# A change to a kernel

A Trainium2 kernel in raw Bass. Each change is traced through the code before it is run; then its result is given, and at the end why.

## The inputs

From the reference program:

~~~python
D_MODEL = 1024
BATCH = 1
SEQ = 1024
DEPTH = 1
DEC_BATCH = 8
DEC_SEQ = 4
PAST_LEN = 8192
PAGE_SIZE = 128
S5_WIDTH = D_MODEL // 4
S5_GROUP = 16
S5_GROUPS = S5_WIDTH // S5_GROUP
S5_STATE = 64
S5_DT_MIN = 1e-3
S5_DT_MAX = 1e-1
RW_WIDTH = D_MODEL // 2
RW_HEAD = 64
RW_HEADS = RW_WIDTH // RW_HEAD
RW_DECAY_LORA = 32
RW_AAA_LORA = 32
RW_GATE_LORA = 64
RW_COLS = 3 * RW_WIDTH + RW_DECAY_LORA + RW_AAA_LORA + RW_GATE_LORA
RW_SPLITS = (RW_WIDTH, 2 * RW_WIDTH, 3 * RW_WIDTH, 3 * RW_WIDTH + RW_DECAY_LORA,
             3 * RW_WIDTH + RW_DECAY_LORA + RW_AAA_LORA)
RW_GN_EPS = 1e-5 * RW_HEAD
HG_WIDTH = D_MODEL // 4
HG_HEAD = 64
HG_HEADS = HG_WIDTH // HG_HEAD
HG_CHUNK = 16
HG_GATE_FLOOR = 1e-30
N_BRANCH = 3
IN_COLS = S5_WIDTH + RW_COLS + 4 * HG_WIDTH + N_BRANCH * D_MODEL
D_FF = 256 * ((8 * D_MODEL // 3 + 255) // 256)
CONV_W = 3
RMS_EPS = 1e-6
F32 = jnp.float32
kernel_name = 'hybrid_s5_rwkv7_hgrn2_convffn_step'
~~~

The reference program's inputs, by name, type and shape:

~~~text
x_prompt: float32 [1, 1024, 1024]
x_sample: float32 [8, 4, 1024]
c_prompt: float32 [1, 1024]
c_sample: float32 [8, 1024]
state_s5: float32 [1, 8, 16, 64, 2]
state_rwkv_shift: float32 [1, 8, 1664]
state_rwkv: float32 [1, 8, 8, 64, 64]
state_hgrn: float32 [1, 8, 4, 64, 64]
state_ffn_conv: float32 [1, 8, 2, 5632]
w_ada: float32 [1, 1024, 6144]
b_ada: float32 [1, 6144]
g_mix: float32 [1, 1024]
g_ffn: float32 [1, 1024]
w_in: float32 [1, 1024, 6016]
s5_lambda_re: float32 [1, 16, 64]
s5_lambda_im: float32 [1, 16, 64]
s5_log_dt: float32 [1, 16]
s5_b_re: float32 [1, 16, 64, 16]
s5_b_im: float32 [1, 16, 64, 16]
s5_c_re: float32 [1, 16, 16, 64]
s5_c_im: float32 [1, 16, 16, 64]
s5_d: float32 [1, 256]
s5_w_glu: float32 [1, 256, 256]
s5_b_glu: float32 [1, 256]
rw_mu: float32 [1, 1664]
rw_w0: float32 [1, 512]
rw_w2: float32 [1, 32, 512]
rw_a0: float32 [1, 512]
rw_a2: float32 [1, 32, 512]
rw_g2: float32 [1, 64, 512]
rw_k_k: float32 [1, 512]
rw_k_a: float32 [1, 512]
rw_r_k: float32 [1, 8, 64]
rw_ln_w: float32 [1, 512]
rw_ln_b: float32 [1, 512]
hg_lb: float32 [1, 256]
hg_norm: float32 [1, 256]
w_lift_a: float32 [1, 256, 1024]
w_lift_b: float32 [1, 512, 1024]
w_lift_c: float32 [1, 256, 1024]
w_out: float32 [1, 1024, 1024]
w_up: float32 [1, 1024, 5632]
conv_w: float32 [1, 3, 5632]
conv_b: float32 [1, 5632]
w_down: float32 [1, 2816, 1024]
final_g: float32 [1024]
~~~

## The kernel

This version passes the check below. Parts that the changes do not touch are left out, as marked.

~~~python
import math
from contextlib import ExitStack
import concourse.bass as bass
from concourse import mybir
F32 = mybir.dt.float32
BF16 = mybir.dt.bfloat16
ALU = mybir.AluOpType
ACT = mybir.ActivationFunctionType
MUL, ADD, SUB, MAX = ALU.mult, ALU.add, ALU.subtract, ALU.max
P = 128
D = 1024
KT = D // P
# ... lines 13 to 79 left out
def trunk(nc, I, O):
# ... lines 81 to 83 left out
    with ctx:
# ... lines 85 to 92 left out
        ident = sb("ident", [P, P])
# ... lines 94 to 123 left out
        ps = ctx.enter_context(nc.psum_tensor("ps", [P, 8, 512], F32))
        pb = [ps[:, i, :] for i in range(8)]
# ... lines 126 to 130 left out
        def par(name, j=0, n=1, lo=0, hi=P):
            for t, rows in enumerate(ROWS):
                at = 0
                for nm, k in rows:
                    if nm == name:
                        return PAR[lo:hi, t, at + j:at + j + n]
# ... lines 137 to 239 left out
        index = {(k, c): i for i, (k, c, _) in enumerate(chunks)}
        signals = [0]
        for _, _, n in chunks:
# ... lines 243 to 278 left out
        def freed_by(i):
            k, c, _ = chunks[i]
# ... lines 281 to 289 left out
        for i, (k, c, _) in enumerate(chunks):
# ... lines 291 to 432 left out
        def down_t1(half, k0, k1):
            homes_ = (carve(21056, 2 * HT), carve(22640, HT), Yf[:, 7392:7392 + 2 * HT]), (carve(24220, 6 * HT),)
            for (lo, hi), home in zip(T1_PARTS[half], homes_[half]):
                if lo <= k0 and k1 <= hi:
                    return tiles(home)[:, k0 - lo:k1 - lo, :]
# ... lines 438 to 475 left out
        def _(sp):
# ... lines 477 to 486 left out
            def weights(i):
                k, c, _ = chunks[i]
# ... lines 489 to 542 left out
            for lo, hi, nm in ((0, 32, "rw_w2"), (32, 64, "rw_a2"), (64, 128, "rw_g2")):
                sp.dma_start(Lw[lo:hi, :], I[nm][0]).then_inc(sem("mixer_in"), 16)
# ... lines 545 to 575 left out
            for i in range(index[("out", 1)], len(chunks)):
                k, c, _ = chunks[i]
# ... lines 578 to 613 left out
        def _(pool):
# ... lines 615 to 620 left out
            for m in (ident[:], sel[:], cs32):
                step(pool.memset(m, 0.0))
            step(pool.affine_select(out=ident[:], in_=ident[:], compare_op=ALU.not_equal, fill=1.0, base=0,
# ... lines 624 to 751 left out
                    sub_set(n, 7)
                    w_step(S124[0][0], S124[0][1], AE[0], ADD)
                    w_step(S124[0][2], AE[1], S124[0][1], SUB)
                    pool.wait_ge(sem("gemm_done"), product(E - 1, 5))
                    w_step(S124[1][0], S124[1][1], AO[0], ADD)
                    fourth_input(4, E - 1, 6)
                    pool.wait_ge(sem("gemm_done"), product(E - 1, 7))
                    w_step(S124[1][2], AO[1], S124[1][1], SUB)
                pool.wait_ge(sem("gemm_done"), sub_product(n, 6, SUB_ORDER[-1]))
                if E == HALVES[1][0]:
                    for q in range(2):
                        pool.wait_ge(sem(f"x_put{q}"), 64)
                sub_set(n, 4)
                if E + 2 in (HALVES[0][1], HALVES[1][1]):
                    half = (HALVES[0][1], HALVES[1][1]).index(E + 2)
                    K, i = down_k(half), index[("down", (HALVES[half][0], 0))]
                    pool.wait_ge(sem(f"w_in{i % 2}"), loads[i])
                    pool.wait_ge(sem("gemm_done"), sub_product(n, 7, SUB_ORDER[-1]))
                    S1, S2, S4 = down_s(half, 0)
                    D11, D12, D21, D22 = down_blocks(half, 0)
                    d_step(half, 1, S1, D21, D22, ADD)
                    for k in range(K):
                        d_step(half, 2 + k, down_t1(half, k, k + 1), down_in(half, 0, 1, k, k + 1), down_in(half, 0, 0, k, k + 1), SUB)
                    pool.wait_ge(sem("gemm_done"), flat_product(E, 5))
                    d_step(half, 2 + K, S2, S1, D11, SUB)
                    d_step(half, 3 + K, D21, D11, D21, SUB)
                    if half:
                        pool.wait_ge(sem("gemm_done"), flat_product(E, 3))
                    d_step(half, 4 + K, S4, D12, S2, SUB)
                    if half:
                        continue
                    i = index[("up", E + 2)]
                    AE, AO = blocks(E + 2), blocks(E + 3)
                    pool.wait_ge(sem(f"w_in{i % 2}"), loads[i])
                    w_step(AE[2], AE[0], AE[2], SUB)
                    w_step(AO[2], AO[0], AO[2], SUB)
                    pool.wait_ge(sem("gemm_done"), down_product(0, 3, 2))
                    for A, S2 in zip((AE, AO), second_sums(n + 1)):
                        w_step(S2, A[3], A[2], SUB)
                    sub_set(n + 1, 6)
                    sub_set(n + 1, 7)
                    S2E, S2O = second_sums(n + 1)
                    w_step(S124[0][0], S2E, AE[0], ADD)
                    pool.wait_ge(sem("res_ev"), down_ev(0, 3, 7))
                    w_step(S124[0][2], AE[1], S2E, SUB)
                    w_step(S124[1][0], S2O, AO[0], ADD)
                    w_step(S124[1][2], AO[1], S2O, SUB)
                    continue
                i = index[("up", E + 2)]
                AE, AO = blocks(E + 2), blocks(E + 3)
                pool.wait_ge(sem(f"w_in{i % 2}"), loads[i])
                pool.wait_ge(sem("gemm_done"), sub_product(n, 7, SUB_ORDER[-1]))
                w_step(AE[2], AE[0], AE[2], SUB)
                w_step(AO[2], AO[0], AO[2], SUB)
                w_step(S124[0][1], AE[3], AE[2], SUB)
                w_step(S124[1][1], AO[3], AO[2], SUB)
                sub_set(n + 1, 6)
                pool.wait_ge(sem("gemm_done"), sub_product(n, 4, SUB_ORDER[-1]))
                sub_set(n + 1, 7)
                w_step(S124[0][0], S124[0][1], AE[0], ADD)
                pool.wait_ge(sem("gemm_done"), flat_product(E, 3))
                w_step(S124[0][2], AE[1], S124[0][1], SUB)
                pool.wait_ge(sem("gemm_done"), flat_product(O_, 5))
                w_step(S124[1][0], S124[1][1], AO[0], ADD)
                pool.wait_ge(sem("gemm_done"), flat_product(O_, 3))
                w_step(S124[1][2], AO[1], S124[1][1], SUB)
        @block.tensor
        def _(pe):
            readers = {}
            last_read = {}
            def take(*banks):
                for b in banks:
                    if b in last_read:
                        pe.wait_ge(sem(last_read[b][0]), last_read[b][1])
            def give(name, *banks):
                readers[name] = readers.get(name, 0) + 1
                for b in banks:
                    last_read[b] = (name, readers[name])
            def mm(out, lhsT, rhs, start=True, stop=True):
                return nc.tensor.matmul(out, lhsT, rhs, start=start, stop=stop, skip_group_check=True)
# ... lines 832 to 837 stand in the diff
                    b = ring[0] % 6
                    ring[0] += 1
                    take(b)
                    for k in range(nk):
                        m = mm(pb[b][:, 0:GW], w[:, k, c0:c0 + P], rhs(k)[:, gcol(g)], k == 0, k == nk - 1)
                    m.then_inc(sem("gemm_done"), 1)
                    give(reader, b)
            def arrived(i):
                pe.wait_ge(sem(arrival(i)), loads[i])
            def gates_part(c, n, k0, k1, b=None):
                b = 6 + n % 2 if b is None else b
                if k0 == 0:
                    arrived(index[("gate", c)])
                    take(b)
                w8 = wslot(index[("gate", c)], 0, 8, P * gate_tiles(c)[1])
                for k in range(k0, k1):
                    m = mm(pb[b][:, 0:GW], w8[:, k, P * (n // G):P * (n // G + 1)], hT[:, k, gcol(n % G)],
                           k == 0, k == KT - 1)
                if k1 == KT:
                    m.then_inc(sem("gemm_done"), 1)
                    give("gate_ev", b)
            pe.wait_ge(sem("consts_ready"), 2)
            pe.wait_ge(sem("c_in"), 32)
            for k in range(KT):
                m = turn(pb[7][:, NSEQ * k:NSEQ * (k + 1)], crow[0:NSEQ, P * k:P * (k + 1)])
            m.then_inc(sem("rows_turned"), 1)
            give("cs_ready", 7)
            def turn_x(*tiles):
                for i in tiles:
                    n = xrows(i)
                    pe.wait_ge(sem(f"x_in{i // 4 if i < 8 else 1}"), 64 if i < 4 else 80)
                    for half in range(2):
                        b = 2 * (i % 3) + half
                        take(b)
                        for q in range(4):
                            k = 4 * half + q
                            m = turn(pb[b][:, P * q:P * q + n], xrow(i)[:, P * k:P * (k + 1)])
                        m.then_inc(sem("x_turned"), 1)
                        give("x_ev", b)
            def ada_rows(c, b):
                i = index[("ada", c)]
                arrived(i)
                w = wslot(i, 0, 8, 512)
                take(b)
                for h in range(2):
                    for q in range(4):
                        m = mm(pb[b][32 * q:32 * q + 32, :], (cs32 if c < 8 else cs32b)[:, 4 * h + q, :], w[:, 4 * h + q, :], h == 0, h == 1)
                m.then_inc(sem("gemm_done"), 1)
                give("ada_ev", b)
            def ada_cols(c, b):
                pe.wait_ge(sem("ada_ev"), c + 1)
                row = adaT[:, c % 2, :] if c < 4 else adaT2[:, c % 2, :] if c < 8 else adaT3
                at = 4 * c if c < 4 else 0
                if c >= 4:
                    take(b)
                for q in range(4):
                    t = at + q
                    m = mm(pb[b][:, NSEQ * t:NSEQ * (t + 1)], row[:, P * q:P * (q + 1)], sel[:, :])
                m.then_inc(sem("ada_done"), 1)
                if c >= 4:
                    give("mod_rest", b)
            pe.wait_ge(sem("cs_ready"), 1)
            turn_x(0, 1, 2, 3, 4)
            ada_rows(0, 6)
            turn_x(5, 6, 7)
            ada_rows(1, 7)
            turn_x(8)
            pe.wait_ge(sem("consts_ready"), 4)
            take(4, 5)
            pe.wait_ge(sem("small_in"), 16 * N_SMALL)
            for t in range(3):
                m = turn(pb[4][:, P * t:P * (t + 1)], rows[:, t, :])
            m.then_inc(sem("rows_turned"), 1)
            give("par_ready", 4)
            for k in range(RT):
                turn(pb[5][:, NS * k:NS * (k + 1)], shrow[0:NS, P * k:P * (k + 1)])
            for ri in range(2):
                for j in range(NJ):
                    m = turn(pb[5][:, 128 + NS * (NJ * ri + j):128 + NS * (NJ * ri + j + 1)],
                             s5row[0:NS, 256 * j + ri:256 * (j + 1):2])
# ... lines 918 to 983 left out
            for q in range(4):
                m = rep4(7, slice(2 * q, 2 * q + 2), ident[:, 32 * q:32 * q + 32], par("s5_d", 0, 2))
# ... lines 986 to 1152 left out
            for j in range(4):
# ... lines 1154 to 1169 left out
                def gates(lo, hi):
                    for n in range(lo // KT, (hi - 1) // KT + 1):
                        gates_part(4 + 2 * j + n // 6, n % 6, max(lo - KT * n, 0), min(hi - KT * n, KT))
# ... lines 1173 to 1209 left out
                def values_b(bt):
                    take(0, 1)
                    for kind, src in ((0, Vp), (1, Bp)):
                        for c, par_, i, hp, sd in both(bt):
                            m = mm(pb[par_][sd, col64(4 * kind + i)], src[hp, c, :], idS[hp, :])
                    m.then_inc(sem("tk_done"), 1)
                    give("tk_ev", 0, 1)
                def x_turned(bt, b):
                    take(b, b + 1)
                    for c, par_, i, hp, sd in both(bt):
                        m = mm(pb[b + par_][hp, col64(i)], X[sd, pos(c), :], idS[sd, :])
                    m.then_inc(sem("tk_done"), 1)
                    give("tk_ev", b, b + 1)
                gates(0, 3)
                pe.wait_ge(sem("pads_ready"), 4 * j + 2)
                with_a_r(Bp, 0, 2)
                gates(3, 6)
                pe.wait_ge(sem("pads_ready"), 4 * j + 3)
                take(0, 1)
                for bt in range(2):
                    for c, par_, i, hp, sd in both(bt):
                        m = mm(pb[par_][sd, col64(c // 2)], Kp[hp, c, :], idS[hp, :])
                m.then_inc(sem("tk_done"), 1)
                give("tk_ev", 0, 1)
                gates(6, 8)
                with_a_r(Bp, 1, 4)
                gates(8, 11)
                pe.wait_ge(sem("la_ev"), 5 * j + 1)
                x_turned(0, 0)
                gates(11, 14)
                x_turned(1, 2)
                gates(14, 16)
                with_a_r(Kp, 0, 4)
                gates(16, 19)
                pe.wait_ge(sem("pads_ready"), 4 * j + 4)
                values_b(0)
                gates(19, 22)
                with_a_r(Kp, 1, 2)
                gates(22, 24)
                values_b(1)
                take(4, 5)
                for bt in range(2):
                    for c, par_, i, hp, sd in both(bt):
                        m = mm(pb[4 + bt][hp, col64(4 * par_ + i)], ARp[hp, c, 0, :], idS[hp, :])
                m.then_inc(sem("tk_done"), 1)
                give("tk_ev", 4, 5)
                def yy(l, s):
                    pe.wait_ge(sem("lt_ready"), level_at(j, l, s))
                    if l > 1:
                        pe.wait_ge(sem("zx_ev"), 8 * j + 2 * (l - 2) + s + 1)
                    take(2 * s, 2 * s + 1)
                    for c, par_, i, hp, sd in both(s):
                        m = mm(pb[2 * s + par_][hp, col64(i)], LT[sd, lane(c), :], X[sd, pos(c), :])
                    m.then_inc(sem("yy_done"), 1)
                    give("yy_ev", 2 * s, 2 * s + 1)
                def zt_ready(l, s):
                    pe.wait_ge(sem("yy_ev"), level_at(j, l, s))
                    if l == 1:
                        pe.wait_ge(sem("tk_ev"), 6 * j + 2 + s)
                    else:
                        pe.wait_ge(sem("zt_ev"), level_at(j, l - 1, s))
                def zx(l, s):
                    zt_ready(l, s)
                    take(2 * s, 2 * s + 1)
                    for c, par_, i, hp, sd in both(s):
                        m = mm(pb[2 * s + par_][sd, col64(4 + i)], XT[hp, lane(c), :], Yb[hp, lane(c), :])
                    m.then_inc(sem("zx_done"), 1)
                    give("zx_ev", 2 * s, 2 * s + 1)
                def xt_turned(l, s):
                    pe.wait_ge(sem("zx_ev"), 8 * j + 2 * (l - 1) + s + 1)
                    take(4, 5)
                    for c, par_, i, hp, sd in both(s):
                        m = mm(pb[4 + par_][hp, col64(4 * s + i)], X[sd, pos(c), :], idS[sd, :])
                    m.then_inc(sem("zt_done"), 1)
                    give("zt_ev", 4, 5)
                def zt(l, s):
                    zt_ready(l, s)
                    take(4 + s)
                    for c, par_, i, hp, sd in both(s):
                        m = mm(pb[4 + s][hp, col64(4 * par_ + i)], Yb[hp, lane(c), :], XT[hp, lane(c), :])
# ... lines 1290 to 1300 stand in the diff
                m.then_inc(sem("wy_done"), 1)
                give("wy_ev", 6, 7)
                for l in range(1, last):
                    for s in range(2):
                        zx(l, s)
                        k = 3 * KT + 3 * (2 * (l - 1) + s)
                        gates(k, k + 3)
                        yy(l + 1, s)
                        xt_turned(l, s)
                gates(48, 52)
                zt(last, 0)
                zt(last, 1)
                pe.wait_ge(sem("cs_ready"), 2)
                ada_rows(8 + j, 7)
                pe.wait_ge(sem("tk_ev"), 6 * (j + 1))
                for s in range(2):
                    pe.wait_ge(sem("zt_ev"), level_at(j, last, s))
                    if s == 0:
                        take(0, 1)
                    for c, par_, i, hp, sd in both(s):
                        m = mm(pb[par_][sd, col64(c // 2)], XT[hp, lane(c), :], LTm[hp, lane(c), :])
                    if s:
                        m.then_inc(sem("wy_done"), 1)
                        give("wy_ev", 0, 1)
                    else:
                        take(2, 3)
                        pe.wait_ge(sem("wy_ev"), 2 * j + 1)
                    for c, par_, i, hp, sd in both(s):
                        m = mm(pb[2 + par_][sd, col64(c // 2)], XT[hp, lane(c), :], W0[hp, pos(c), :])
                m.then_inc(sem("wy_done"), 1)
                give("u0_ev", 2, 3)
                take(4, 5)
                for s in range(2):
                    for c, par_, i, hp, sd in both(s):
                        mm(pb[4 + par_][hp, col64(c // 2)], Kt_[sd, pos(c), :], vb(c, 0)[sd, :], c < 2, False)
                pe.wait_ge(sem("wy_ev"), 2 * (j + 1))
                take(0, 1)
                gates(52, 54)
                for s in range(2):
                    for c, par_, i, hp, sd in both(s):
                        m = mm(pb[par_][hp, col64(c // 2)], YT[sd, pos(c), :], vb(c, 1)[sd, :])
                m.then_inc(sem("gm_done"), 1)
                give("gm_ev", 0, 1)
                pe.wait_ge(sem("u0_ev"), j + 1)
                for s in range(2):
                    for c, par_, i, hp, sd in both(s):
                        m = mm(pb[4 + par_][hp, col64(c // 2)], vb(c, 1)[sd, :], U0[sd, pos(c), :], False, False)
                m.then_inc(sem("gm_done"), 1)
                readers["s_ready"] = 16 * j + 15
                give("s_ready", 4, 5)
                def quads(c):
                    for x in (c, c + 1):
                        for hh in range(2):
                            yield x, x % 2, half_of(hh), side(x, hh)
                def y_part(c):
                    for x, par_, hp, sd in quads(c):
                        mm(pb[2 + par_][hp, col64(x // 2)], vb(x, 0)[sd, :], KA[sd, lane(x), 1, :], c == 0, False)
                    for x, par_, hp, sd in quads(c):
                        m = mm(pb[2 + par_][hp, col64(x // 2)], U0[sd, pos(x), :], LA[sd, lane(x), 1, :], False, False)
                    return m
                def ar_part(s):
                    for c, par_, i, hp, sd in both(s):
                        m = mm(pb[par_][hp, col64(c // 2)], YT[sd, pos(c), :], LA[sd, lane(c), 1, :])
                    return m
                def y_carried(c):
                    return heads(lambda hp: mm(pb[2 + c % 2][hp, col64(c // 2)], Sb[hp, c - 1, :], ARp[hp, c, 1, :], False, True))
                gt1 = pb[1][:, 320:320 + P].rearrange("p (a t) -> p a t", a=2)
                take(2, 3)
                for c in range(0, 8, 2):
# ... lines 1370 to 1375 stand in the diff
                    heads(lambda hp: mm(pb[4 + par_][hp, col64(i)], Gm[hp, pos(c), :], Sb[hp, c - 1, :], False, True))\
                        .then_inc(sem("ds_done"), 1)
                    if c == 1:
                        y_part(8)
                        y_part(10)
                    elif c == 2:
                        y_part(12)
                        y_part(14).then_inc(sem("y_part"), 1)
                    elif c == 3:
                        take(0, 1)
                        ar_part(0)
                    elif c == 4:
                        ar_part(1).then_inc(sem("gm_done"), 1)
                        readers["ar_ready"] = 4 * j + 3
                        give("ar_ready", 0, 1)
                    elif c == 5:
                        ada_cols(8 + j, 7)
                    elif c < 9:
                        gates(48 + c, 49 + c if c < 8 else 58)
                    else:
                        if c == 9:
                            pe.wait_ge(sem("y_part"), j + 1)
                            pe.wait_ge(sem("ar_ready"), 4 * (j + 1))
                        y_carried(2 * c - 17)
                        y_carried(2 * c - 16)
                    if c == 9:
                        take(0)
                        for x, src in enumerate((Vp, Bp, Kp)):
                            m = heads(lambda hp: mm(pb[0][hp, 64 * x:64 * x + 64], src[hp, 16, :], idS[hp, :]))
                        m.then_inc(sem("dec_done"), 1)
                        give("dec_copied", 0)
                    elif c == 10 or c == 11:
                        if c == 10:
                            take(1)
                        x, src = c - 10, (Bp, Kp)[c - 10]
                        heads(lambda hp: mm(pb[1][hp, P * x:P * (x + 1)], src[hp, 16, :],
                                            ARp[hp, 16, :, :].rearrange("p a b -> p (a b)")))
                        if c == 11:
                            heads(lambda hp: mm(pb[1][hp, 2 * P:2 * P + 64], ARp[hp, 16, 0, :], Bp[hp, 16, :]))\
                                .then_inc(sem("dec_done"), 1)
                            give("dec_made", 1)
                    elif c > 11:
                        for n in range(2 * c - 24, 2 * c - 22):
                            ts_ = slice(LS * n, LS * (n + 1))
                            m = heads(lambda hp: mm(gt1[hp, :, ts_], Sin[hp, n, :], ARp[hp, 16, :, ts_]))
                        if c == 15:
                            m.then_inc(sem("dec_done"), 1)
                            give("dec_made", 1)
                y_carried(15).then_inc(sem("ry_done"), 1)
                give("ry_ev", 2, 3)
                gates(58, 60)
                pe.wait_ge(sem("dec_made"), 4 * j + 1)
                take(5)
                heads(lambda hp: mm(pb[5][hp, 0:64], dLT[hp, :], dX[hp, :])).then_inc(sem("dec_done"), 1)
                give("dec_copied", 5)
                gates(60, 62)
                pe.wait_ge(sem("dec_made"), 4 * j + 2)
                take(0)
                def dg(hp):
                    mm(pb[0][hp, 0:64], GTs[hp, 0, :], idS[hp, :], True, False)
                    return mm(pb[0][hp, 0:64], dLK[hp, 1, 0, :], dT[hp, 0, :], False, True)
                heads(dg).then_inc(sem("dec_done"), 1)
                give("dec_copied", 0)
                pe.wait_ge(sem("dec_copied"), 3 * j + 2)
                take(1)
                heads(lambda hp: mm(pb[1][hp, 0:64], dYb[hp, :], dXT[hp, :])).then_inc(sem("dec_done"), 1)
                give("dec_made", 1)
                gates(62, 64)
                pe.wait_ge(sem("dec_made"), 4 * j + 3)
                pe.wait_ge(sem("dec_copied"), 3 * j + 3)
                take(4)
                heads(lambda hp: mm(pb[4][hp, 0:64], dXT[hp, :], dLTm[hp, :])).then_inc(sem("dec_done"), 1)
                give("dec_made", 4)
                gates(64, 66)
                pe.wait_ge(sem("dec_made"), 4 * j + 4)
                take(5)
                def dds(hp):
                    mm(pb[5][hp, :], dT[hp, 1, :], Um[hp, :, :].rearrange("p a b -> p (a b)"), True, False)
                    return mm(pb[5][hp, :], dT[hp, 2, :], Vm[hp, :, :].rearrange("p a b -> p (a b)"), False, True)
                heads(dds).then_inc(sem("dds_done"), 1)
# ... lines 1456 to 1825 left out
        def _(act):
# ... lines 1827 to 2057 left out
                act.wait_ge(sem("dec_done"), 7 * j + 1)
                copy(dT[:].rearrange("p a b -> p (a b)"), pb[0][:, 0:192]).then_inc(sem("dec_copied"), 1)
                act.wait_ge(sem("dec_done"), 7 * j + 4)
                copy(dYb, pb[5][:, 0:64]).then_inc(sem("dec_copied"), 1)
                act.wait_ge(sem("dec_done"), 7 * j + 5)
                copy(dLTm, pb[0][:, 0:64]).then_inc(sem("dec_copied"), 1)
# ... lines 2064 to 2286 left out
        def _(dve):
# ... lines 2288 to 2316 left out
            for i in range(XQ):
                n = xrows(i)
                step(v.tensor_scalar(dgr[0:n, i, :], ident[0:n, :], xrs[0:n, i:i + 1], None, MUL), "dg_ready")
# ... lines 2320 to 2662 left out
            for j in range(4):
# ... lines 2664 to 2693 left out
                for _ in range(3):
# ... lines 2695 to 2750 left out
                dve.wait_ge(sem("dec_done"), 7 * j + 3)
# ... lines 2752 to 2766 left out
                dve.wait_ge(sem("dec_copied"), 3 * j + 1)
                step(tt(Vm[:], over(dT[:, 0, :]), seqs, MUL))
                dve.wait_ge(sem("dec_done"), 7 * j + 6)
                step(tt(dXT, pb[1][:, 0:64], dXT, ADD), "dec_made")
                dve.wait_ge(sem("dec_done"), 7 * j + 7)
# ... lines 2772 to 2793 left out
            def four_sums(blocks_, S, lo, hi, name="s_sums"):
                A11, A12, A21, A22 = blocks_
                S1, S2, S4 = S
                for o, a, b, op in ((S1, A21, A22, ADD), (S2, S1, A11, SUB), (A21, A11, A21, SUB), (S4, A12, S2, SUB))[lo:hi]:
                    step(tt(o, a, b, op), name)
            def out_sums(r, lo, hi):
                i = index[("out", r // 2)]
                dve.wait_ge(sem(f"w_in{i % 2}"), loads[i])
                four_sums(out_blocks(r), SM[r % 2], lo, hi)
# ... lines 2803 to 2828 left out
            def sums(r, lo, hi):
                i = index[("up", 2 * (r // 2))]
                dve.wait_ge(sem(f"w_in{i % 2}"), loads[i])
                four_sums(blocks(r), S124[r % 2], lo, hi)
            def down_sums(half, c, lo, hi):
                i = index[("down", (HALVES[half][0], c))]
                dve.wait_ge(sem(f"w_in{i % 2}"), loads[i])
                four_sums(down_blocks(half, c), down_s(half, c), lo, hi, "dn_sums")
# ... lines 2837 to 3113 left out
    I = dict(zip(_INS, args[:len(_INS)]))
# ... lines 3115 to 3144 left out
~~~

## The check

Each version is built for the chip and then run in the instruction-level simulator with its race detector on. The run must end, and the outputs must be finite and agree with the reference within bounds. A version can fail by a data race, a semaphore race, a deadlock, NaN or inf, wrong values, a read of memory that it has not written, or a refusal by the build. The simulator fills memory that was never written with NaN and refuses most reads of bytes that still belong to an earlier tile.

## Change 1, to the kernel above

~~~diff
--- before.py
+++ after.py
@@ -832,6 +832,9 @@
             def turn(out, in_):
                 n = in_.shape[0]
                 return nc.tensor.transpose(out, in_, ident[0:n, 0:n])
+            def busy(b, n, lo=0, start=True):
+                for _ in range(n):
+                    mm(pb[b][:, lo:lo + P], ident[:], ident[:], start, start)
             ring = [0]
             def gemm(w, c0, nk, rhs, reader):
                 for g in range(G):
@@ -1290,11 +1293,14 @@
                     m.then_inc(sem("zt_done"), 1)
                     give("zt_ev", 4 + s)
                 last = LEVELS - 1
+                take(7)
+                busy(7, 6)
                 yy(1, 0)
                 yy(1, 1)
+                take(6, 7)
+                busy(6, 4)
                 pe.wait_ge(sem("la_ev"), 5 * (j + 1))
                 pe.wait_ge(sem("tk_ev"), 6 * j + 5)
-                take(6, 7)
                 for s in range(2):
                     for c, par_, i, hp, sd in both(s):
                         m = mm(pb[6 + par_][hp, col64(c // 2)], KA[sd, lane(c), 0, :], vb(c, 0)[sd, :])
@@ -1370,6 +1376,8 @@
                     y_part(c)
                 for c in range(1, 16):
                     par_, i = c % 2, c // 2
+                    if c > 9:
+                        busy(7, 2, 384, False)
                     pe.wait_ge(sem("s_ready"), 16 * j + c)
                     if c == 1:
                         pe.wait_ge(sem("gm_ev"), j + 1)
~~~

### Trace

1. The hunks, in order.
- Hunk 1 defines `busy(b, n, lo, start)`: n matmuls of `ident` by `ident` into `pb[b][:, lo:lo + P]`, with no increment.
- Hunk 2 adds `take(7)` and `busy(7, 6)` before `yy(1, 0)`, moves `take(6, 7)` above the `la_ev` and `tk_ev` waits, and adds `busy(6, 4)` after it. It writes columns 0:128 of banks 7 and 6.
- Hunk 3 adds `busy(7, 2, 384, False)` for c = 10..15, into bank 7, columns 384:512, with start and stop False.

2. Operands. `ident` is a [128, 128] SBUF tile that already serves as lhsT in `rep4(7, ..., ident[:, 32 * q:32 * q + 32], ...)`. The output is 128 fp32 columns, and 384 + 128 = 512 stays inside one bank. Pool writes `ident` by `memset` and `affine_select`, and the PE passes `pe.wait_ge(sem("consts_ready"), 2)` before `turn` first reads it. The values are 0 and 1.

3. Who last held bank 7 at hunk 2? `gates_part` uses `b = 6 + n % 2` with n taken mod 6. For j = 0, `gates(0, 3)`, `(3, 6)` and `(6, 8)` fill n = 0 in bank 6. Then 8..16 fill n = 1 in bank 7 and 16..24 fill n = 2 in bank 6. `gates(22, 24)` gives k1 = 24 − 16 = 8 = KT, so all three groups end with `give("gate_ev", b)`. No accumulation is open at either `busy`. `take(7)` waits on the `gate_ev` count of n = 1, so `busy(7, 6)` follows that read.

4. Can the earlier `take(6, 7)` hang? It waits for `gate_ev` of n = 2, and the matmuls and `gemm_done` increment for n = 2 precede it on the PE. `take(7)` now stands before `yy(1, 0)`, where the old wait stood after `yy(1, 1)`. A hang needs the n = 1 evacuation to queue behind a `yy_done` wait. The `gate_ev` increments are left out. The printed order puts n = 1 three `gates` calls before `yy`, which shows no cycle.

5. Does the junk survive? The matmuls into `pb[6 + par_][hp, col64(c // 2)]` use the default `start=True` and overwrite, and their reader follows `wy_done`. The Trainium skill, "PSUM — Partial Sum Buffer", states that matmuls start and complete in program order, so the busy writes land first.

6. Bank 7 at hunk 3. n = 5 (40..48) and n = 7 (56..64, n % 6 = 1) use bank 7. `ada_rows(8 + j, 7)` gives `ada_ev`. At c = 5, `ada_cols(8 + j, 7)` takes bank 7, writes it and gives `mod_rest`. The calls for c = 6, 7, 8 are `gates(54, 55)`, `gates(55, 56)` and `gates(56, 58)`. The last has n = 7 and k0 = 0, so `take(7)` waits on `mod_rest` before k = 0, 1 are issued. The busy writes at c ≥ 10 therefore follow that reader. The next reader of bank 7 is the `gate_ev` evacuation after `gates(62, 64)`, ordered by `gemm_done` on a later matmul. No other engine holds bank 7 during c = 10..15, on any j.

7. The group for n = 7 is open from c = 8 to `gates(62, 64)`. Does busy disturb it? `start=False` clears no bits. The group covers `pb[7][:, 0:GW]`, so the question is whether GW ≤ 384. The definition of GW is left out. The printed calls use n % 6 with `n // G` as the column tile and `n % G` as the token group. The tokens number 1024 + 8·4 = 1056. G = 3 gives GW = 352, while G = 2 gives 528, which exceeds a bank. G = 6 gives 176. Every legal case ends below column 384, so the columns are disjoint.

8. Does the non-start matmul accumulate onto unwritten bytes? `ada_rows` writes `pb[b][32 * q:32 * q + 32, :]` for q = 0..3, which is all 512 columns on all partitions of bank 7, earlier in the same j. The PSUM page states that a start matmul clears the bits of the whole bank on its quadrants. The k = 0 matmul of n = 7 does this on all four quadrants. The first busy at c = 10 therefore overwrites 384:512, and the other eleven add, reaching 12 on the diagonal. The values are finite.

9. Later users of columns 384:512. The gate reader's lines are left out; the group it reads occupies 0:GW. The next j's `wy` matmuls and `ada_rows` (`h == 0`) start their groups and overwrite. The `readers` counts do not change, because `busy` neither gives nor increments.

10. Forecast. No printed line gives a race, an open group cleared or an unwritten read. The riskiest new access is `busy(7, 2, 384, False)` inside the open gate group. It is closed by the `take(b)` at `k0 == 0` in `gates(56, 58)`, by `start=False`, and by GW ≤ 352. The residual risk is a hang from the earlier `take(7)`. The version should pass.

Verdict before the run: it passes the check (chance of passing: 85 in 100).

### Result

The version passed the check.

## Why change 1 passed

A near version failed with a data race:

~~~text
PsumBankConflict: PSUM bank conflict (core 0): Activation READ(ps) and the earlier PE WRITE(ps) both use PSUM bank 0, partitions 0-31, and nothing orders them: the earlier instruction is PE instruction #3009 and engine Activation is only synchronized with PE instructions through #3007.
Prior Instruction I-4900 :  PE Matmult out=[dt.float32@ps_set+384:[[4096, 128], [1, 128]]] in=[dt.float32@ident_set:[[128, 128], [1, 128]], dt.float32@ident_set:[[128, 128], [1, 128]]] start_tensor_calc=True stop_tensor_calc=True tile_size=(128, 128) tile_position=(0, 0) 
[cut]
~~~

From that version to this one:

~~~diff
--- before.py
+++ after.py
@@ -833,7 +833,7 @@
                 n = in_.shape[0]
                 return nc.tensor.transpose(out, in_, ident[0:n, 0:n])
-            def busy(b, n, lo=0):
+            def busy(b, n, lo=0, start=True):
                 for _ in range(n):
-                    mm(pb[b][:, lo:lo + P], ident[:], ident[:])
+                    mm(pb[b][:, lo:lo + P], ident[:], ident[:], start, start)
             ring = [0]
             def gemm(w, c0, nk, rhs, reader):
@@ -1378,5 +1378,5 @@
                     par_, i = c % 2, c // 2
                     if c > 9:
-                        busy(0, 2, 384)
+                        busy(7, 2, 384, False)
                     pe.wait_ge(sem("s_ready"), 16 * j + c)
                     if c == 1:
~~~

The riskiest place is `busy(7, 2, 384, False)` at c = 10..15, which has no `take` of its own. The Trainium skill, "PSUM — Partial Sum Buffer", gives the deciding rule: two engines unordered on one bank × quadrant collide even on disjoint columns. The message applies the same rule.

Bank 7 is safe because `gates(56, 58)` at c = 8 runs `take(b)` at `k0 == 0`, behind the `mod_rest` reader. The next `give` of bank 7 is inside `gates(62, 64)`, after the last filler.

The near version's `busy(0, 2, 384)` used bank 0, matching I-4900 (`ps_set+384`, `ident_set` operands). At c = 9 the PE writes `pb[0][hp, 64 * x:64 * x + 64]` and increments `dec_done`. The message as shown does not name the Activation instruction. It is likely `copy(dT[:]..., pb[0][:, 0:192])` after `dec_done` ≥ 7j + 1, with #3007 likely that incrementing matmul. The filler at c = 10 (#3009) followed with no `take(0)`. In the passing version the next printed write to bank 0 is `dg`, behind `take(0)`.

`False` keeps the bits of the open gate group in bank 7. A start there would clear them, by the same page (not run). The simulator pass settles nothing about the chip.

The trace in hindsight. Step 6 decided it: `take(7)` on `mod_rest` in `gates(56, 58)`, and no bank 7 reader until `gates(62, 64)`. Recounted, step 8's 6 × 2 = 12 matmuls and step 7's 1056 / 3 = 352 hold.

Several steps rested on left-out lines or inference:
- Step 2 assumed Pool increments `consts_ready` after writing `ident`, and that `rep4`, whose body is not printed, uses `ident` as lhsT.
- Step 4 relied on the unprinted `gate_ev` order.
- Step 6's "No other engine holds bank 7" took the `give` calls as a full list of readers.
- Step 7 inferred GW from the token count.
- Step 9 relied on the unprinted gate reader.

The pass settles, in the simulator only, the hang doubt about the earlier `take(7)` and the overlap doubt about GW.

To carry over. When filler matmuls are added into spare PSUM columns, check the whole bank in every quadrant they write: another engine's earlier accesses must be ordered before them and its later ones after them, since disjoint columns do not prevent a collision. If an accumulation group is open in that bank, check that the filler carries no start flag and avoids the group's columns.
